# Computing the middle SwiGLU chunks already transposed, with weights stationary and activations moving

A Trainium2 kernel in raw Bass, reviewed for correctness before it was run.

## The reference

~~~python
import jax
import jax.numpy as jnp
from jax import lax
import numpy as np
D_MODEL = 1024
BATCH = 1
SEQ = 256
DEPTH = 2
N_HEADS = 16
HEAD_DIM = D_MODEL // N_HEADS
ROPE_DIM = HEAD_DIM // 4
ROPE_THETA = 500000.0
NSA_KV_HEADS = 4
NSA_GROUP = N_HEADS // NSA_KV_HEADS
CMP_BLOCK = 32
CMP_STRIDE = 16
CMP_HIDDEN = 256
SEL_BLOCK = 64
SEL_TOPK = 16
WINDOW = 512
NSA_Q_CHUNK = 128
NSA_Q_DIM = N_HEADS * HEAD_DIM
NSA_KV_DIM = NSA_KV_HEADS * HEAD_DIM
NSA_IN = NSA_Q_DIM + 6 * NSA_KV_DIM + 3 * N_HEADS
MOBA_BLOCK = 256
MOBA_TOPK = 3
MOBA_Q_CHUNK = 64
D_FF = -(-8 * D_MODEL // (3 * 256)) * 256
ALPHA = (2 * DEPTH) ** 0.25
BETA = (8 * DEPTH) ** -0.25
N_NSA = (DEPTH + 1) // 2
N_MOBA = DEPTH // 2
LN_EPS = 1e-5
LARGE = 1e30
kernel_name = 'hybrid_nsa_moba_deepnorm'
def rope_partial(x, pos):
    inv = ROPE_THETA ** (-jnp.arange(0, ROPE_DIM, 2, dtype=jnp.float32) / ROPE_DIM)
    ang = pos.astype(jnp.float32)[..., None] * inv
    cos = jnp.cos(ang)[:, :, None, :]
    sin = jnp.sin(ang)[:, :, None, :]
    xr = x[..., :ROPE_DIM].astype(jnp.float32)
    x1, x2 = xr[..., :ROPE_DIM // 2], xr[..., ROPE_DIM // 2:]
    rot = jnp.concatenate([x1 * cos - x2 * sin, x2 * cos + x1 * sin], axis=-1).astype(x.dtype)
    return jnp.concatenate([rot, x[..., ROPE_DIM:]], axis=-1)
def masked_softmax(s, mask):
    return jax.nn.softmax(jnp.where(mask, s, -LARGE), axis=-1)
def layer_norm(x, g, b):
    xf = x.astype(jnp.float32)
    mu = jnp.mean(xf, axis=-1, keepdims=True)
    var = jnp.mean(jnp.square(xf - mu), axis=-1, keepdims=True)
    y = (xf - mu) * lax.rsqrt(var + LN_EPS)
    return (y * g + b).astype(x.dtype)
def compress(k, pos_emb, w1, w2):
    B, S, G, hd = k.shape
    n_cmp = (S - CMP_BLOCK) // CMP_STRIDE + 1
    idx = jnp.arange(n_cmp)[:, None] * CMP_STRIDE + jnp.arange(CMP_BLOCK)[None, :]
    blocks = k[:, idx] + pos_emb[None, None, :, None, :]
    blocks = blocks.transpose(0, 3, 1, 2, 4).reshape(B, G, n_cmp, CMP_BLOCK * hd)
    return jax.nn.gelu(blocks @ w1) @ w2
def nsa_mixer(h, pos, w_in, w_o, ck_pos, ck_w1, ck_w2, cv_pos, cv_w1, cv_w2):
    B, S, _ = h.shape
    G, R, hd, CH = NSA_KV_HEADS, NSA_GROUP, HEAD_DIM, NSA_Q_CHUNK
    proj = h @ w_in
    q = rope_partial(proj[..., :NSA_Q_DIM].reshape(B, S, N_HEADS, hd), pos).reshape(B, S, G, R, hd)
    kv = proj[..., NSA_Q_DIM:NSA_Q_DIM + 6 * NSA_KV_DIM].reshape(B, S, 6, G, hd)
    gates = jax.nn.sigmoid(proj[..., NSA_Q_DIM + 6 * NSA_KV_DIM:].astype(jnp.float32)).reshape(B, S, G, R, 3)
    k_cmp = rope_partial(kv[:, :, 0], pos)
    v_cmp = kv[:, :, 1]
    k_sel = rope_partial(kv[:, :, 2], pos)
    v_sel = kv[:, :, 3]
    k_win = rope_partial(kv[:, :, 4], pos)
    v_win = kv[:, :, 5]
    kc = compress(k_cmp, ck_pos, ck_w1, ck_w2)
    vc = compress(v_cmp, cv_pos, cv_w1, cv_w2)
    n_cmp = kc.shape[2]
    cmp_start = jnp.arange(n_cmp) * CMP_STRIDE
    cmp_end = cmp_start + CMP_BLOCK - 1
    n_sel = S // SEL_BLOCK
    n_top = min(SEL_TOPK, n_sel)
    sel_ids = jnp.arange(n_sel)
    sel_start = sel_ids * SEL_BLOCK
    lo = jnp.maximum(cmp_start[:, None], sel_start[None, :])
    hi = jnp.minimum(cmp_end[:, None], sel_start[None, :] + SEL_BLOCK - 1)
    overlap = jnp.clip(hi - lo + 1, 0, None).astype(jnp.float32) / CMP_STRIDE
    ks_blk = k_sel.reshape(B, n_sel, SEL_BLOCK, G, hd).transpose(0, 3, 1, 2, 4)
    vs_blk = v_sel.reshape(B, n_sel, SEL_BLOCK, G, hd).transpose(0, 3, 1, 2, 4)
    kw_pad = jnp.pad(k_win, ((0, 0), (WINDOW, 0), (0, 0), (0, 0)))
    vw_pad = jnp.pad(v_win, ((0, 0), (WINDOW, 0), (0, 0), (0, 0)))
    scale = HEAD_DIM ** -0.5
    b_ix = jnp.arange(B)[:, None, None, None]
    g_ix = jnp.arange(G)[None, :, None, None]
    def step(c):
        qs = c * CH
        tq = qs + jnp.arange(CH)
        qc = lax.dynamic_slice_in_dim(q, qs, CH, axis=1)
        gc = lax.dynamic_slice_in_dim(gates, qs, CH, axis=1)
        s = jnp.einsum('bqgrd,bgnd->bgrqn', qc, kc).astype(jnp.float32) * scale
        m = cmp_end[None, :] <= tq[:, None]
        p_cmp = masked_softmax(s, m) * jnp.any(m, axis=-1)[:, None]
        o_cmp = jnp.einsum('bgrqn,bgnd->bqgrd', p_cmp.astype(vc.dtype), vc)
        imp = jnp.einsum('bgrqn,nj->bgqj', p_cmp, overlap)
        blk = tq // SEL_BLOCK
        causal = sel_start[None, :] <= tq[:, None]
        forced = (sel_ids[None, :] == 0) | (sel_ids[None, :] == blk[:, None]) | (sel_ids[None, :] == blk[:, None] - 1)
        score = jnp.where(forced, LARGE, jnp.where(causal, imp, -LARGE))
        _, sel = lax.top_k(score, n_top)
        kg = ks_blk[b_ix, g_ix, sel].reshape(B, G, CH, n_top * SEL_BLOCK, hd)
        vg = vs_blk[b_ix, g_ix, sel].reshape(B, G, CH, n_top * SEL_BLOCK, hd)
        kpos = sel[..., None] * SEL_BLOCK + jnp.arange(SEL_BLOCK)
        msel = (kpos <= tq[:, None, None]).reshape(B, G, 1, CH, n_top * SEL_BLOCK)
        s = jnp.einsum('bqgrd,bgqkd->bgrqk', qc, kg).astype(jnp.float32) * scale
        p = masked_softmax(s, msel)
        o_sel = jnp.einsum('bgrqk,bgqkd->bqgrd', p.astype(vg.dtype), vg)
        kwc = lax.dynamic_slice_in_dim(kw_pad, qs, CH + WINDOW, axis=1)
        vwc = lax.dynamic_slice_in_dim(vw_pad, qs, CH + WINDOW, axis=1)
        kpos_w = qs - WINDOW + jnp.arange(CH + WINDOW)
        dist = tq[:, None] - kpos_w[None, :]
        mw = (kpos_w[None, :] >= 0) & (dist >= 0) & (dist < WINDOW)
        s = jnp.einsum('bqgrd,bkgd->bgrqk', qc, kwc).astype(jnp.float32) * scale
        p = masked_softmax(s, mw)
        o_win = jnp.einsum('bgrqk,bkgd->bqgrd', p.astype(vwc.dtype), vwc)
        o = gc[..., 0:1] * o_cmp + gc[..., 1:2] * o_sel + gc[..., 2:3] * o_win
        return o.reshape(B, CH, NSA_Q_DIM).astype(h.dtype)
    out = lax.map(step, jnp.arange(S // CH))
    out = out.transpose(1, 0, 2, 3).reshape(B, S, NSA_Q_DIM)
    return out @ w_o
def moba_mixer(h, pos, w_in, w_o):
    B, S, _ = h.shape
    H, hd, CH, BLK = N_HEADS, HEAD_DIM, MOBA_Q_CHUNK, MOBA_BLOCK
    proj = h @ w_in
    q = rope_partial(proj[..., :D_MODEL].reshape(B, S, H, hd), pos)
    k = rope_partial(proj[..., D_MODEL:2 * D_MODEL].reshape(B, S, H, hd), pos)
    v = proj[..., 2 * D_MODEL:].reshape(B, S, H, hd)
    n_blk = -(-S // BLK)
    pad = n_blk * BLK - S
    kb = jnp.pad(k, ((0, 0), (0, pad), (0, 0), (0, 0))).reshape(B, n_blk, BLK, H, hd).transpose(0, 3, 1, 2, 4)
    vb = jnp.pad(v, ((0, 0), (0, pad), (0, 0), (0, 0))).reshape(B, n_blk, BLK, H, hd).transpose(0, 3, 1, 2, 4)
    kmean = jnp.mean(kb.astype(jnp.float32), axis=3)
    k_eff = min(MOBA_TOPK, max(n_blk - 1, 1))
    scale = HEAD_DIM ** -0.5
    b_ix = jnp.arange(B)[:, None, None, None]
    h_ix = jnp.arange(H)[None, :, None, None]
    blk_ids = jnp.arange(n_blk)
    def step(c):
        qs = c * CH
        tq = qs + jnp.arange(CH)
        cur = qs // BLK
        qc = lax.dynamic_slice_in_dim(q, qs, CH, axis=1)
        gate = jnp.einsum('bqhd,bhnd->bhqn', qc.astype(jnp.float32), kmean)
        gate = jnp.where(blk_ids < cur, gate, -LARGE)
        _, sel = lax.top_k(gate, k_eff)
        valid = sel < cur
        kg = kb[b_ix, h_ix, sel].reshape(B, H, CH, k_eff * BLK, hd)
        vg = vb[b_ix, h_ix, sel].reshape(B, H, CH, k_eff * BLK, hd)
        msel = jnp.broadcast_to(valid[..., None], valid.shape + (BLK,)).reshape(B, H, CH, k_eff * BLK)
        k_own = lax.dynamic_index_in_dim(kb, cur, axis=2, keepdims=False)
        v_own = lax.dynamic_index_in_dim(vb, cur, axis=2, keepdims=False)
        own_pos = cur * BLK + jnp.arange(BLK)
        mown = jnp.broadcast_to(own_pos[None, :] <= tq[:, None], (B, H, CH, BLK))
        s_sel = jnp.einsum('bqhd,bhqkd->bhqk', qc, kg).astype(jnp.float32) * scale
        s_own = jnp.einsum('bqhd,bhkd->bhqk', qc, k_own).astype(jnp.float32) * scale
        p = masked_softmax(jnp.concatenate([s_sel, s_own], axis=-1), jnp.concatenate([msel, mown], axis=-1))
        p = p.astype(vg.dtype)
        o = (jnp.einsum('bhqk,bhqkd->bqhd', p[..., :k_eff * BLK], vg)
             + jnp.einsum('bhqk,bhkd->bqhd', p[..., k_eff * BLK:], v_own))
        return o.reshape(B, CH, D_MODEL).astype(h.dtype)
    out = lax.map(step, jnp.arange(S // CH))
    out = out.transpose(1, 0, 2, 3).reshape(B, S, D_MODEL)
    return out @ w_o
def swiglu(h, wg, wu, wd):
    return (jax.nn.silu(h @ wg) * (h @ wu)) @ wd
def setup_inputs(seed: int = 0) -> dict:
    key = jax.random.key(seed)
    ks = jax.random.split(key, 20)
    def nrm(k, shape, s):
        return jax.random.normal(k, shape, jnp.float32) * s
    x = nrm(ks[0], (BATCH, SEQ, D_MODEL), 1.0)
    positions = jnp.broadcast_to(jnp.arange(SEQ, dtype=jnp.int32)[None, :], (BATCH, SEQ))
    nsa_col = np.ones((NSA_IN,), np.float32)
    for m in (1, 3, 5):
        s0 = NSA_Q_DIM + m * NSA_KV_DIM
        nsa_col[s0:s0 + NSA_KV_DIM] = BETA
    nsa_w_in = nrm(ks[1], (N_NSA, D_MODEL, NSA_IN), D_MODEL ** -0.5) * jnp.asarray(nsa_col)
    nsa_w_o = nrm(ks[2], (N_NSA, NSA_Q_DIM, D_MODEL), BETA * NSA_Q_DIM ** -0.5)
    nsa_ck_pos = nrm(ks[3], (N_NSA, CMP_BLOCK, HEAD_DIM), 0.02)
    nsa_ck_w1 = nrm(ks[4], (N_NSA, CMP_BLOCK * HEAD_DIM, CMP_HIDDEN), (CMP_BLOCK * HEAD_DIM) ** -0.5)
    nsa_ck_w2 = nrm(ks[5], (N_NSA, CMP_HIDDEN, HEAD_DIM), CMP_HIDDEN ** -0.5)
    nsa_cv_pos = nrm(ks[6], (N_NSA, CMP_BLOCK, HEAD_DIM), 0.02)
    nsa_cv_w1 = nrm(ks[7], (N_NSA, CMP_BLOCK * HEAD_DIM, CMP_HIDDEN), (CMP_BLOCK * HEAD_DIM) ** -0.5)
    nsa_cv_w2 = nrm(ks[8], (N_NSA, CMP_HIDDEN, HEAD_DIM), CMP_HIDDEN ** -0.5)
    moba_col = np.ones((3 * D_MODEL,), np.float32)
    moba_col[2 * D_MODEL:] = BETA
    moba_w_in = nrm(ks[9], (N_MOBA, D_MODEL, 3 * D_MODEL), D_MODEL ** -0.5) * jnp.asarray(moba_col)
    moba_w_o = nrm(ks[10], (N_MOBA, D_MODEL, D_MODEL), BETA * D_MODEL ** -0.5)
    ffn_wg = nrm(ks[11], (DEPTH, D_MODEL, D_FF), D_MODEL ** -0.5)
    ffn_wu = nrm(ks[12], (DEPTH, D_MODEL, D_FF), D_MODEL ** -0.5)
    ffn_wd = nrm(ks[13], (DEPTH, D_FF, D_MODEL), BETA * D_FF ** -0.5)
    ln1_g = 1.0 + nrm(ks[14], (DEPTH, D_MODEL), 0.02)
    ln1_b = nrm(ks[15], (DEPTH, D_MODEL), 0.02)
    ln2_g = 1.0 + nrm(ks[16], (DEPTH, D_MODEL), 0.02)
    ln2_b = nrm(ks[17], (DEPTH, D_MODEL), 0.02)
    return {'x': x, 'positions': positions,
            'nsa_w_in': nsa_w_in, 'nsa_w_o': nsa_w_o,
            'nsa_ck_pos': nsa_ck_pos, 'nsa_ck_w1': nsa_ck_w1, 'nsa_ck_w2': nsa_ck_w2,
            'nsa_cv_pos': nsa_cv_pos, 'nsa_cv_w1': nsa_cv_w1, 'nsa_cv_w2': nsa_cv_w2,
            'moba_w_in': moba_w_in, 'moba_w_o': moba_w_o,
            'ffn_wg': ffn_wg, 'ffn_wu': ffn_wu, 'ffn_wd': ffn_wd,
            'ln1_g': ln1_g, 'ln1_b': ln1_b, 'ln2_g': ln2_g, 'ln2_b': ln2_b}
def reference(x, positions, nsa_w_in, nsa_w_o, nsa_ck_pos, nsa_ck_w1, nsa_ck_w2,
              nsa_cv_pos, nsa_cv_w1, nsa_cv_w2, moba_w_in, moba_w_o,
              ffn_wg, ffn_wu, ffn_wd, ln1_g, ln1_b, ln2_g, ln2_b):
    for i in range(DEPTH):
        j = i // 2
        if i % 2 == 0:
            a = nsa_mixer(x, positions, nsa_w_in[j], nsa_w_o[j], nsa_ck_pos[j], nsa_ck_w1[j],
                          nsa_ck_w2[j], nsa_cv_pos[j], nsa_cv_w1[j], nsa_cv_w2[j])
        else:
            a = moba_mixer(x, positions, moba_w_in[j], moba_w_o[j])
        x = layer_norm(ALPHA * x + a, ln1_g[i], ln1_b[i])
        f = swiglu(x, ffn_wg[i], ffn_wu[i], ffn_wd[i])
        x = layer_norm(ALPHA * x + f, ln2_g[i], ln2_b[i])
    return x
_drawn_inputs = setup_inputs
def setup_inputs(seed=0):
    import zlib
    import numpy as np
    out = dict(_drawn_inputs(seed))
    spreads = {}
    factors = {'nsa_ck_pos': 32.116, 'nsa_ck_w1': 5.706, 'nsa_ck_w2': 5.522, 'nsa_cv_pos': 28.62}
    for name, (base, spread) in spreads.items():
        noise = np.random.default_rng([zlib.crc32(name.encode()), seed]).standard_normal(out[name].shape)
        drawn = base * np.exp(spread * noise) if base else spread * noise
        out[name] = jnp.asarray(drawn.astype(out[name].dtype))
    for name, factor in factors.items():
        out[name] = (out[name] * factor).astype(out[name].dtype)
    return out
~~~

## The kernel before

This version passed the check below.

Parts that the change does not touch are left out, as marked.

~~~python
import math
from contextlib import ExitStack
import numpy as np
import concourse.bass as bass
from concourse import mybir
S = 256
D = 1024
HD = 64
NH = 16
KV = 4
HALF = 2
P = 128
KT = D // P
FF = 2816
FC = 256
NFC = FF // FC
CB = 32
CS = 16
NCMP = (S - CB) // CS + 1
HID = 256
ROPE = HD // 4
THETA = 500000.0
ALPHA = (2 * 2) ** 0.25
EPS = 1e-5
SCALE = HD ** -0.5
NEG = -1e30
UNIT = 2048
SLOTS = 3
NSA_CHUNKS = 5
MOBA_CHUNKS = 6
U_NSA = 0
U_WO0 = U_NSA + 2 * NSA_CHUNKS
U_FF0 = U_WO0 + 4
U_MOBA = U_FF0 + 3 * NFC
U_WO1 = U_MOBA + 2 * MOBA_CHUNKS
U_FF1 = U_WO1 + 4
UNITS = U_FF1 + 3 * NFC
NSA_JOBS = 16
MOBA_JOBS = 8
JOBS = NSA_JOBS + MOBA_JOBS
def build(nc, x_rows, x_cols, stream, w_gates, w1, w2, cpos, positions, norms, out):
# ... lines 42 to 45 left out
    ALU = mybir.AluOpType
    ACT = mybir.ActivationFunctionType
    AX = mybir.AxisListType
    with ExitStack() as ctx:
        def sb(name, shape, dt=f32):
            return ctx.enter_context(nc.sbuf_tensor(name, shape, dt))
        def sem(name):
            return ctx.enter_context(nc.semaphore(name))
# ... lines 54 to 114 left out
        ps = ctx.enter_context(nc.psum_tensor("ps", [P, 8, 512], f32))
# ... lines 116 to 164 left out
        pv_done = sem("pv_done")
        silu_ready = sem("silu_ready")
        first_sums = sem("first_sums")
        first_silu = sem("first_silu")
        first_h = sem("first_h")
        h_ready = sem("h_ready")
        hT_done = sem("hT_done")
        h_hi_ready = sem("h_hi_ready")
        h_lo_ready = sem("h_lo_ready")
        sums_done = sem("sums_done")
        var_ready = sem("var_ready")
        rstd_ready = sem("rstd_ready")
        x_ready = sem("x_ready")
        xT_done = sem("xT_done")
        v_step = sem("v_step")
        g_step = sem("g_step")
        stored = sem("stored")
        block = ctx.enter_context(nc.Block())
        SMALL = 6
        A_X, A_O0, A_N0, A_N1, A_O1 = 4, 12, 16, 20, 28
        KC, VC, Q0, Q1, KS, KW, MQ0, MQ1, MK0, MK1 = range(10)
        X_QUARTERS = ((0, 0), (1, 0), (0, 1), (1, 1))
        def nsa_job(i):
            t, branch = i // 2, i % 2
            s = branch * KV + t // 2
            return t, s, (128 * s + 64, 128 * s), branch == 0, branch == 1
        def moba_job(i):
            return i, i, (192 * i, 192 * i + 64), True, True
        NSA = dict(jobs=NSA_JOBS, job=nsa_job, j0=0, a0=A_X, u=U_WO0)
        MOBA = dict(jobs=MOBA_JOBS, job=moba_job, j0=NSA_JOBS, a0=A_N1, u=U_WO1)
        MOBA_BANKS = [0, 2, 0, 2, 6, 6]
        SUM_BANK = [0, 4, 0, 4]
        acc_flat = ps[:, :, :].rearrange("p b n -> p (b n)")
        x_cols_raw = twice[:, :, :, :, :].rearrange("p h g t d -> p h (g t d)")
        def x_quarter(of, q):
            half, part = X_QUARTERS[q]
            return of[:, half, 512 * part:512 * (part + 1)]
        a_hi_flat = a_hi[:, :, :, :].rearrange("p h k r -> p h (k r)")
        a_lo_flat = a_lo[:, :, :, :].rearrange("p h k r -> p h (k r)")
        set_ps = ps[:, 4:6, :].rearrange("p b (t r) -> p (b t) r", r=S)
        hT_ps = ps[:, 2, :].rearrange("p (h t r) -> p h t r", h=HALF, t=2)
        def out_ps(t):
            return ps[:, 6 + t % 2, 0:S].rearrange("p (h r) -> p h r", h=HALF)
        win_ps = ps[:, 2:4, :].rearrange("p b (t r) -> p (b t) r", r=S)
        def set_target(k, lo, hi):
            if k in (Q0, Q1, MQ0, MQ1):
                i = k % 2 if k >= MQ0 else k - Q0
                return qT[lo:hi, 4 * i:4 * i + 4, :]
            i = (k - KS) if k < MQ0 else k - MK0
            return kz[lo:hi, 4 * i:4 * i + 4, lo // HD, :]
        @block.sync
        def _(sp):
            def load_x(q):
                sp.dma_start(x_quarter(x_cols_raw, q), x_quarter(x_cols, q)).then_inc(xT_in[q], 16)
            def load_half(u, part):
                at = slice(UNIT // 2 * part, UNIT // 2 * (part + 1))
                sp.dma_start(raw[:, u, at], stream[u, :, at]).then_inc(first_in[u] if part == 0 else raw_in[u], 16)
            load_x(0)
            load_half(0, 0)
            load_x(1)
            load_half(0, 1)
            load_x(2)
            load_half(1, 0)
            load_x(3)
            load_half(1, 1)
            sp.dma_start(pos_i[:, :], positions).then_inc(small_in, 16)
            sp.dma_start(wg_raw[:, :, :], w_gates).then_inc(small_in, 16)
            sp.dma_start(cpos_sb[:, :, :], cpos).then_inc(small_in, 16)
            sp.dma_start(w2k_sb[:, :, 0, :], w2[:, 0, :, :]).then_inc(small_in, 16)
            sp.dma_start(w2k_sb[:, :, 1, :], w2[:, 0, :, :]).then_inc(small_in, 16)
            sp.dma_start(w2v_sb[:, :, :], w2[:, 1, :, :]).then_inc(small_in, 16)
            sp.dma_start(raw[:, 2, :], stream[2]).then_inc(raw_in[2], 16)
            with sp.Fori(1, UNITS // SLOTS) as t:
                for s in range(SLOTS):
                    sp.wait_ge(lo_ready, (t - 1) * SLOTS + s + 1)
                    unit = stream[bass.ds(t * SLOTS + s, 1), :, :].rearrange("a p n -> (a p) n")
                    sp.dma_start(raw[:, s, :], unit).then_inc(raw_in[s], 16)
            for part in range(4):
                sp.wait_ge(x_ready, 12 + part + 1)
                half, at = part // 2, slice(512 * (part % 2), 512 * (part % 2 + 1))
                sp.dma_start(out[half, :, at], x[:, half, at]).then_inc(stored, 16)
            sp.wait_ge(stored, 16 * 4)
# ... lines 247 to 306 left out
        def _(act):
            units = [0]
            def copy(dst, src, scale=1.0):
                return nc.scalar.activation(dst, src, ACT.Copy, scale=scale)
            def round_unit(s, arrived, used):
                act.wait_ge(raw_in[s], arrived)
                if used is not None:
                    act.wait_ge(w_used, used)
                copy(w_hi[:, s, :], raw[:, s, :]).then_inc(hi_ready, 1)
            def round_to(end):
                for u in range(units[0], end):
                    round_unit(u % SLOTS, 16 * (u // SLOTS + 1), u - SLOTS + 1 if u >= SLOTS else None)
                units[0] = max(units[0], end)
            def write_twice(b, lo, hi):
                for t in range(2):
                    last = copy(twice[:, :, lo:hi, t, :],
                                rows[:, b, :, HD * lo:HD * hi].rearrange("p h (g d) -> p h g d", d=HD))
                return last
            def copy_set(k):
                act.wait_ge(turned, k + 1)
                if k == Q0:
                    act.wait_ge(consts, 2)
                copy(set_target(k, 0, HD), (win_ps if k == KW else set_ps)[0:HD]).then_inc(set_a, 1)
            act.wait_ge(warm, 1)
            copy(cmp_stat[:, 3, 0:1], minus_half[:, :])
            def x_hi(q):
                act.wait_ge(xT_in[q], 16)
                copy(x_quarter(a_hi_flat, q), x_quarter(x_cols_raw, q)).then_inc(a_hi_ready, 1)
            def half_hi(u, part):
                at = slice(UNIT // 2 * part, UNIT // 2 * (part + 1))
                if part == 0:
                    act.wait_ge(first_in[u], 16)
                else:
                    act.wait_ge(raw_in[u], 16)
                copy(w_hi[:, u, at], raw[:, u, at]).then_inc(first_hi if part == 0 else hi_ready, 1)
            x_hi(0)
            half_hi(0, 0)
# ... lines 344 to 357 left out
            act.wait_ge(small_in, 16 * SMALL)
            copy(wg_hi[:, :, :], wg_raw[:, :, :]).then_inc(wg_hi_ready, 1)
            round_to(4)
            load_w1(1)
            act.wait_ge(w_used, 2)
            copy(rows[:, 0, :, :], ps[:, 0:2, :]).then_inc(evac, 1)
            round_to(5)
            load_w1(2)
# ... lines 366 to 375 left out
            load_w1(3)
            act.wait_ge(w_used, 4)
            copy(rows[:, 1, :, :], ps[:, 2:4, :], SCALE).then_inc(evac, 1)
            round_to(8)
            act.wait_ge(w_used, 6)
            copy(rows[:, 0, :, :], ps[:, 0:2, :], SCALE).then_inc(evac, 1)
            copy_set(Q0)
            round_to(9)
# ... lines 384 to 386 left out
            act.wait_ge(hidT_done, 1)
            copy(hidT[:, :, :, :, 0:NCMP].rearrange("p k m g n -> p (k m) g n"),
                 ps[:, 6, 0:256].rearrange("p (a c) -> p a c", c=64)[:, :, 0:KV * NCMP]
                 .rearrange("p a (g n) -> p a g n", n=NCMP)).then_inc(hid_ready, 1)
            round_to(10)
            act.wait_ge(w_used, 8)
            copy(rows[:, 1, :, :], ps[:, 2:4, :]).then_inc(evac, 1)
            copy_set(Q1)
            act.wait_ge(roped, 4)
# ... lines 396 to 402 left out
            act.wait_ge(e_cmpT_done, 1)
            copy(e_cmpT, ps[:, 1, :].rearrange("p (b h r) -> p b h r", b=2, h=HALF)).then_inc(e_cmpT_ready, 1)
            act.dma_start(x[:, :, :], x_rows).then_inc(x_in, 16)
            def attend(jobs, job, j0, a0, u, evacuate_values):
# ... lines 407 to 420 left out
                def outputs_hi(i):
                    act.wait_ge(pv_done, j0 + i + 1)
                    t = job(i)[0]
                    copy(a_hi[:, :, t, :], out_ps(t)).then_inc(a_hi_ready, 1)
                exp(0)
                exp(1)
                round_to(u + 2)
                evacuate_values()
                for i in range(jobs):
                    if i >= 2 and job(i - 2)[4]:
                        outputs_hi(i - 2)
                    if i == jobs - 2:
                        round_to(u + 3)
                    act.wait_ge(pT_done, j0 + i + 1)
                    if i >= 2:
                        act.wait_ge(pv_done, j0 + i - 1)
                    copy(probsT[:, i % 2, 0:512], ps[:, 4, :]).then_inc(pT_ready_a, 1)
                    if i + 2 < jobs:
                        exp(i + 2)
                round_to(u + 4)
                for i in range(jobs - 2, jobs):
                    if job(i)[4]:
                        outputs_hi(i)
            def norm_hi(l, u):
                round_to(u + 2)
                for half in range(HALF):
                    for part in range(2):
                        act.wait_ge(xT_done, 4 * l + 2 * half + part + 1)
                        copy(a_hi[:, half, 4 * part:4 * part + 4, :],
                             ps[:, 4 - SUM_BANK[l] + 2 * half + part, :].rearrange("p (k r) -> p k r", k=4)
                             ).then_inc(a_hi_ready, 1)
                    if half == 0:
                        round_to(u + 3)
            def ffn(u0, c0):
                def silu_of(c, whole):
                    act.wait_ge(w_used, whole)
                    nc.scalar.activation(silu[:, :, :], ps[:, 0:2, 0:FC], ACT.Silu).then_inc(silu_ready, 1)
                def hidden_hi(c, hi=h_hi):
                    act.wait_ge(hT_done, c0 + c + 1)
                    copy(hi[:, :, :, :], hT_ps).then_inc(h_hi_ready, 1)
                def round_in(c, j):
                    round_unit((u0 + j) % SLOTS, ((u0 + j) // SLOTS + 1) * 16 + c * 16, 3 * c + (u0 + j - 2))
                act.wait_ge(first_sums, u0 // U_FF1 + 1)
                nc.scalar.activation(silu[:, 0, :], ps[:, 0, 0:FC], ACT.Silu).then_inc(first_silu, 1)
                act.wait_ge(w_used, u0 + 2)
                nc.scalar.activation(silu[:, 1, :], ps[:, 1, 0:FC], ACT.Silu).then_inc(silu_ready, 1)
                round_to(u0 + 4)
                hidden_hi(0)
                round_to(u0 + 5)
                with act.Fori(1, NFC - 1) as c:
                    round_in(c, 2)
                    silu_of(c, 3 * c + (u0 + 1))
                    round_in(c, 3)
                    hidden_hi(c)
                    round_in(c, 4)
                units[0] = u0 + 3 * (NFC - 1) + 2
                c = NFC - 1
                round_to(u0 + 3 * c + 3)
                silu_of(c, u0 + 3 * c + 1)
                hidden_hi(c, last_hi)
                round_to(min(UNITS, u0 + 3 * c + 5))
            def nsa_values():
                act.wait_ge(w_used, U_WO0)
                act.wait_ge(v_zero, 1)
                copy(values[:, :, 0:1024].rearrange("p h (n t d) -> p h n t d", t=2, d=HD)[:, :, :, 1, :],
                     ps[:, 6:8, :].rearrange("p h (n d) -> p h n d", d=HD)).then_inc(evac, 1)
            def moba_values(n):
                act.wait_ge(w_used, U_MOBA + 2 * (4 + n) + 2)
                tiles = values[:, :, 768 * n:768 * (n + 1)].rearrange("p h (t c) -> p h t c", c=192)
                sums_of = ps[:, 6:8, :].rearrange("p h (t j d) -> p h t j d", j=2, d=HD)
                for j in range(2):
                    last = copy(tiles[:, :, :, 128 * j:128 * j + HD], sums_of[:, :, :, j, :])
                last.then_inc(evac, 1)
            attend(**NSA, evacuate_values=nsa_values)
            norm_hi(0, U_FF0)
            ffn(U_FF0, 0)
            norm_hi(1, U_MOBA)
            for n in range(MOBA_CHUNKS - 1):
                if 2 <= n:
                    copy_set(MQ0 + n - 2)
                round_to(min(U_MOBA + 2 * n + 4, U_WO1))
                act.wait_ge(w_used, U_MOBA + 2 * n + 2)
                b = n % 2
                if n in (2, 3):
                    act.wait_ge(turned, MQ0 + n - 1)
                if n < 4:
                    copy(rows[:, b, :, :], ps[:, 2 * b:2 * b + 2, :], SCALE if n < 2 else 1.0).then_inc(evac, 1)
                else:
                    act.wait_ge(v_zero, 2)
                    moba_values(0)
# ... lines 511 to 513 left out
            attend(**MOBA, evacuate_values=lambda: moba_values(1))
            norm_hi(2, U_FF1)
            ffn(U_FF1, NFC)
        @block.vector
        def _(dve):
# ... lines 519 to 524 left out
            def step(ins):
                steps[0] += 1
                ins.then_inc(v_step, 1)
                return steps[0]
            def minus(dst, a, b):
                return nc.vector.tensor_tensor(dst, a, b, ALU.subtract)
            def rest_of_unit(s, rounded):
                dve.wait_ge(hi_ready, rounded)
                minus(w_lo[:, s, :], raw[:, s, :], w_hi[:, s, :].bitcast(f32)).then_inc(lo_ready, 1)
            def rest_to(end):
                for u in range(units[0], end):
                    rest_of_unit(u % SLOTS, u + 1)
                units[0] = max(units[0], end)
            def rotate(b, chunks, count, heads):
                dve.wait_ge(evac, chunks)
                r = rows[:, b, :, 0:heads * HD].rearrange("p h (n d) -> p h n d", d=HD)
                t, u = turn[:, 0, :, 0:heads, :], turn[:, 1, :, 0:heads, :]
                def wide(table, lo, hi):
                    return table[:, :, lo:hi].unsqueeze(2).to_broadcast([P, HALF, heads, hi - lo])
                nc.vector.tensor_tensor(t, r[:, :, :, 0:16], wide(cos2, 0, 16), ALU.mult)
                nc.vector.tensor_tensor(u[:, :, :, 0:8], r[:, :, :, 8:16], wide(sin2, 0, 8), ALU.mult)
                link(nc.vector.tensor_tensor(u[:, :, :, 8:16], r[:, :, :, 0:8], wide(sin2, 8, 16), ALU.mult))
                nc.vector.tensor_tensor(r[:, :, :, 0:16], t, u, ALU.add).then_inc(roped, 1)
                dve.wait_ge(roped, count)
            def copy_set(k):
                dve.wait_ge(turned, k + 1)
# ... lines 551 to 555 left out
            def half_lo(u, part):
                at = slice(UNIT // 2 * part, UNIT // 2 * (part + 1))
                dve.wait_ge(first_hi if part == 0 else hi_ready, u + 1)
                minus(w_lo[:, u, at], raw[:, u, at],
                      w_hi[:, u, at].bitcast(f32)).then_inc(first_lo if part == 0 else lo_ready, 1)
            x_lo(0)
            half_lo(0, 0)
# ... lines 563 to 576 left out
            ROUND = 1.5 * 2.0 ** 23
# ... lines 578 to 585 left out
            LIMIT = 3.1415925
            nc.vector.tensor_scalar(ang[:, 1], ang[:, 0], LIMIT, -LIMIT, ALU.min, ALU.max).then_inc(angles_ready, 1)
            rest_to(3)
            dve.wait_ge(wg_hi_ready, 1)
            minus(wg_lo[:, :, :], wg_raw[:, :, :], wg_hi[:, :, :].bitcast(f32)).then_inc(wg_lo_ready, 1)
            dve.wait_ge(sincos_ready, 1)
            nc.vector.tensor_copy(cos2[:, :, 0:8], ang[:, 2, :, 8:16])
# ... lines 593 to 646 left out
            nc.vector.tensor_tensor(e_cmp[:, :, :, :], e_cmp[:, :, :, :], by_head[:, 0].unsqueeze(3).to_broadcast([P, HALF, NH, 16]),
                                    ALU.mult).then_inc(e_cmp_scaled, 1)
            copy_set(KS)
            copy_set(KW)
            rest_to(U_WO0 + 2)
            def attend(jobs, job, j0, a0, u):
# ... lines 653 to 675 left out
                def outputs_lo(i):
                    t = job(i)[0]
                    dve.wait_ge(a_hi_ready, a0 + t + 1)
                    minus(a_lo[:, :, t, :], out_ps(t), a_hi[:, :, t, :].bitcast(f32)).then_inc(a_lo_ready, 1)
                row_maxima(0)
                row_maxima(1)
# ... lines 682 to 700 left out
            def norm(l, u, a0):
                def quarter_sums(half, part):
                    if half == 1 and (part == 1 or l % 2 == 0):
                        dve.wait_ge(w_used, u - 1 + part)
                    else:
                        dve.wait_ge(sums_done, 5 * (l // 2) + 2 * (l % 2) + 2 * half + part + 1)
                def add_residual(half, part):
                    at = slice(512 * part, 512 * (part + 1))
                    quarter_sums(half, part)
                    return step(nc.vector.scalar_tensor_tensor(x[:, half, at], x[:, half, at], ALPHA,
                                                               ps[:, SUM_BANK[l] + 2 * half + part, :], ALU.mult, ALU.add))
                def quarter_statistics(half, part):
                    dve.wait_ge(v_step, add_residual(half, part))
# ... lines 714 to 718 left out
                def finish(half):
                    for part in range(2):
                        at = slice(512 * part, 512 * (part + 1))
                        last = step(nc.vector.scalar_tensor_tensor(x[:, half, at], x[:, half, at], mean_var[:, l, half, 0:1],
                                                                   gain[:, 0, at], ALU.subtract, ALU.mult))
                    dve.wait_ge(rstd_ready, 2 * l + half + 1)
                    dve.wait_ge(v_step, last)
                    for part in range(2):
                        at = slice(512 * part, 512 * (part + 1))
                        nc.vector.scalar_tensor_tensor(x[:, half, at], x[:, half, at], rstd[:, l, half:half + 1],
                                                       gain[:, 1, at], ALU.mult, ALU.add).then_inc(x_ready, 1)
                def columns_lo(half, part):
                    dve.wait_ge(a_hi_ready, a0 + 2 * half + part + 1)
                    minus(a_lo[:, half, 4 * part:4 * part + 4, :],
                          ps[:, 4 - SUM_BANK[l] + 2 * half + part, :].rearrange("p (k r) -> p k r", k=4),
                          a_hi[:, half, 4 * part:4 * part + 4, :].bitcast(f32)).then_inc(a_lo_ready, 1)
                dve.wait_ge(gain_in, 32 * (l + 1))
                if l == 0:
                    dve.wait_ge(x_in, 16)
                quarter_statistics(0, 0)
                last_quarter_statistics(0)
                finish(0)
                if l < 3:
                    rest_to(u + 1)
                quarter_statistics(1, 0)
                if l < 3:
                    columns_lo(0, 0)
                    columns_lo(0, 1)
                    rest_to(u + 2)
                last_quarter_statistics(1)
                finish(1)
                if l < 3:
                    columns_lo(1, 0)
                    columns_lo(1, 1)
            def ffn(u0, c0):
                def hidden(c):
                    dve.wait_ge(silu_ready, c0 + c + 1)
                    nc.vector.tensor_tensor(h_rows[:, :, :], silu[:, :, :], ps[:, 0:2, FC:2 * FC],
                                            ALU.mult).then_inc(h_ready, 1)
                def hidden_lo(c, hi=h_hi, lo=h_lo):
                    dve.wait_ge(h_hi_ready, c0 + c + 1)
                    minus(lo[:, :, :, :], hT_ps, hi[:, :, :, :].bitcast(f32)).then_inc(h_lo_ready, 1)
                def rest_in(c, j):
                    rest_of_unit((u0 + j) % SLOTS, 3 * c + (u0 + j + 1))
                dve.wait_ge(first_silu, u0 // U_FF1 + 1)
                nc.vector.tensor_tensor(h_rows[:, 0, :], silu[:, 0, :], ps[:, 0, FC:2 * FC], ALU.mult).then_inc(first_h, 1)
                dve.wait_ge(silu_ready, c0 + 1)
                nc.vector.tensor_tensor(h_rows[:, 1, :], silu[:, 1, :], ps[:, 1, FC:2 * FC], ALU.mult).then_inc(h_ready, 1)
                rest_to(u0 + 4)
                hidden_lo(0)
                rest_to(u0 + 5)
                with dve.Fori(1, NFC - 1) as c:
                    rest_in(c, 2)
                    hidden(c)
                    rest_in(c, 3)
                    hidden_lo(c)
                    rest_in(c, 4)
                units[0] = u0 + 3 * (NFC - 1) + 2
                c = NFC - 1
                rest_to(u0 + 3 * c + 3)
                hidden(c)
                hidden_lo(c, last_hi, last_lo)
                rest_to(min(UNITS, u0 + 3 * c + 4))
            attend(**NSA)
            norm(0, U_FF0, A_O0)
            rest_to(U_FF0 + 3)
            ffn(U_FF0, 0)
            rest_to(U_MOBA + 1)
            norm(1, U_MOBA, A_N0)
            rest_to(U_MOBA + 3)
            for n in range(MOBA_CHUNKS - 1):
                if 2 <= n:
                    copy_set(MQ0 + n - 2)
                rest_to(min(U_MOBA + 2 * n + 4, U_WO1))
                if n < 4:
                    rotate(n % 2, NSA_CHUNKS + n + 1, NSA_CHUNKS - 1 + n + 1, 8)
                rest_to(min(U_MOBA + 2 * n + 5, U_WO1))
            copy_set(MK1)
            rest_to(U_WO1)
            attend(**MOBA)
            norm(2, U_FF1, A_O1)
            rest_to(U_FF1 + 3)
            ffn(U_FF1, NFC)
            norm(3, UNITS, None)
        @block.tensor
        def _(pe):
            def product(dst, hi, lo, m_hi, m_lo, start, stop):
                nc.tensor.matmul(dst, hi, m_hi, start=start, stop=False)
                nc.tensor.matmul(dst, hi, m_lo, start=False, stop=False)
                return nc.tensor.matmul(dst, lo, m_hi, start=False, stop=stop)
            def rows_by_weights(u, unit, half, bank, tiles=range(4)):
                s = u % SLOTS
                for k in tiles:
                    at = slice(512 * k, 512 * (k + 1))
                    kt = 4 * unit + k
                    last = product(ps[:, bank, :], a_hi[:, half, kt, :], a_lo[:, half, kt, :],
                                   w_hi[:, s, at], w_lo[:, s, at], start=kt == 0, stop=kt == KT - 1)
                return last
            def one_unit(u, unit, banks, halves=(0, 1), count=None):
                pe.wait_ge(lo_ready, (u if count is None else count) + unit + 1)
                for half in halves:
                    last = rows_by_weights(u + unit, unit, half, banks[half])
                if 1 in halves:
                    last.then_inc(w_used, 1)
            def chunk(u, banks, count=None):
                for unit in range(2):
                    one_unit(u, unit, banks, count=count)
            def turn_x(l, half):
                for part in range(2):
# ... lines 828 to 832 left out
            def first_chunk(u, ready, l):
                for half in range(HALF):
                    if half == 1:
                        turn_x(l, half)
                    for unit in range(2):
                        pe.wait_ge(a_lo_ready, ready + 2 * half + unit + 1)
                        pe.wait_ge(lo_ready, u + unit + 1)
                        last = rows_by_weights(u + unit, unit, half, half)
                        if half == 1:
                            last.then_inc(w_used, 1)
                    if half == 0 and l % 2 == 0:
                        last.then_inc(first_sums, 1)
            def set_free(k):
# ... lines 846 to 860 left out
            for u in range(2):
                for part, split in ((0, first_lo), (1, lo_ready)):
                    pe.wait_ge(split, u + 1)
                    for half in range(HALF):
                        pe.wait_ge(a_lo_ready, 2 * u + half + 1)
                        last = rows_by_weights(u, u, half, half, tiles=range(2 * part, 2 * part + 2))
                last.then_inc(w_used, 1)
            one_unit(2, 0, (2, 3))
            pe.wait_ge(wg_lo_ready, 1)
# ... lines 870 to 957 left out
            def weigh_values(job, j0, i, a0):
# ... lines 959 to 961 left out
                pe.wait_ge(pT_ready_v, j0 + i + 1)
                if t >= 2 and first:
                    pe.wait_ge(a_lo_ready, a0 + t - 1)
                dst = ps[:, 6 + t % 2, 0:S]
                if j0 == 0 and first:
                    nc.tensor.matmul(dst, vcz[:, t // 4, 2 * (t % 4):2 * (t % 4) + 2, :].rearrange("p n d -> p (n d)"),
                                     e_cmpT[:, t // 4, :, :].rearrange("p h r -> p (h r)"), start=True, stop=False)
                for h in range(2):
                    c = slice(cols[h], cols[h] + P)
                    nc.tensor.matmul(dst, values[:, 0, c], probsT[:, b, S * h:S * (h + 1)],
                                     start=j0 > 0 and h == 0, stop=False)
                    last = nc.tensor.matmul(dst[:, P:S], values[:, 1, c], probsT[:, b, 512 + P * h:512 + P * (h + 1)],
                                            start=False, stop=last_one and h == 1)
                last.then_inc(pv_done, 1)
            def attend(jobs, job, j0, a0, u):
                for i in range(jobs):
                    if i + 2 < jobs:
                        scores(job, j0, i + 2)
                    else:
                        if i == jobs - 2:
                            pe.wait_ge(lo_ready, u + 1)
                            pe.wait_ge(a_lo_ready, a0 + 4)
                            pe.wait_ge(p_ready, j0 + jobs - 1)
                        half = i - (jobs - 2)
                        last = rows_by_weights(u, 0, half, 2 * half)
                        if half == 1:
                            last.then_inc(w_used, 1)
                    turn_probs(j0 + i)
                    if i == 1:
# ... lines 991 to 996 left out
            def output_weights(u, a0, l):
                for half in range(HALF):
                    for unit, tiles, c in ((1, 0, 1), (2, 1, 0), (3, 1, 1)):
                        pe.wait_ge(lo_ready, u + unit + 1)
                        if unit == 2:
                            pe.wait_ge(a_lo_ready, a0 + 8)
                        if unit == 3 and half == 1:
                            turn_x(l, 0)
                        last = rows_by_weights(u + unit, tiles, half, 2 * half + c)
                        if half == 1:
                            last.then_inc(w_used, 1)
                        elif unit > 1:
                            last.then_inc(sums_done, 1)
            def ffn(u0, c0, ready, l):
                def down_part(s, half, k, hi, lo, start, stop, c):
                    at = slice(1024 * k + 512 * c, 1024 * k + 512 * (c + 1))
                    return product(ps[:, 4 + 2 * half + c, :], hi[:, half, k, :], lo[:, half, k, :],
                                   w_hi[:, s, at], w_lo[:, s, at], start=start, stop=stop)
                def down(s, start):
                    for half in range(HALF):
                        for k in range(2):
                            for c in range(2):
                                last = down_part(s, half, k, h_hi, h_lo, start and k == 0, False, c)
                    last.then_inc(w_used, 1)
                def turn_hidden(c):
                    pe.wait_ge(h_ready, c0 + c + 1)
                    for half in range(HALF):
                        for t in range(2):
                            last = nc.tensor.transpose(hT_ps[:, half, t, :], h_rows[:, half, P * t:P * (t + 1)], ident[:, :])
                    last.then_inc(hT_done, 1)
                def step(c):
                    chunk(u0 + 2, (0, 1), count=3 * c + (u0 - 1))
                    pe.wait_ge(h_lo_ready, c0 + c)
                    pe.wait_ge(lo_ready, 3 * c + (u0 + 2))
                    down((u0 + 1) % SLOTS, False)
                    turn_hidden(c)
                first_chunk(u0, ready, l)
                pe.wait_ge(lo_ready, u0 + 3)
                pe.wait_ge(first_h, u0 // U_FF1 + 1)
                rows_by_weights(u0 + 2, 0, 0, 0)
                turn_hidden(0)
                rows_by_weights(u0 + 2, 0, 1, 1).then_inc(w_used, 1)
                pe.wait_ge(lo_ready, u0 + 4)
                for half in range(HALF):
                    last = rows_by_weights(u0 + 3, 1, half, half)
                last.then_inc(w_used, 1)
                pe.wait_ge(h_lo_ready, c0 + 1)
                pe.wait_ge(lo_ready, u0 + 5)
                down((u0 + 4) % SLOTS, True)
                turn_hidden(1)
                with pe.Fori(2, NFC - 1) as c:
                    step(c)
                c = NFC - 1
                s_before, s_last = (u0 + 3 * c + 1) % SLOTS, (u0 + 3 * c + 2) % SLOTS
                chunk(u0 + 3 * c - 1, (0, 1))
                pe.wait_ge(h_lo_ready, c0 + c)
                pe.wait_ge(lo_ready, u0 + 3 * c + 2)
                for cols in range(2):
                    down_part(s_before, 0, 0, h_hi, h_lo, False, False, cols)
                turn_hidden(c)
                for cols in range(2):
                    down_part(s_before, 0, 1, h_hi, h_lo, False, False, cols)
                pe.wait_ge(h_lo_ready, c0 + NFC)
                pe.wait_ge(lo_ready, u0 + 3 * NFC)
                for cols in range(2):
                    for k in range(2):
                        last = down_part(s_last, 0, k, last_hi, last_lo, False, k == 1, cols)
                    last.then_inc(sums_done, 1)
                for k in range(2):
                    for cols in range(2):
                        last = down_part(s_before, 1, k, h_hi, h_lo, False, False, cols)
                last.then_inc(w_used, 1)
                for cols in range(2):
                    for k in range(2):
                        last = down_part(s_last, 1, k, last_hi, last_lo, False, k == 1, cols)
                    last.then_inc(sums_done if cols == 0 else w_used, 1)
                if l + 1 < 3:
                    turn_x(l + 1, 0)
            one_unit(8, 1, (6, 7), halves=(0,))
            pe.wait_ge(e_cmp_scaled, 1)
            for hb in range(2):
                for half in range(HALF):
                    at = P * (2 * hb + half)
                    last = nc.tensor.transpose(ps[:, 1, at:at + P],
                                               e_cmp[:, half, 8 * hb:8 * hb + 8, :].rearrange("p n c -> p (n c)"), ident[:, :])
# ... lines 1082 to 1091 left out
            for n in range(MOBA_CHUNKS - 1):
                if n == 0:
                    first_chunk(U_MOBA, A_N0, 1)
                else:
                    if n >= 2:
                        pe.wait_ge(evac, NSA_CHUNKS + n - 1)
                    b = MOBA_BANKS[n]
                    chunk(U_MOBA + 2 * n, (b, b + 1))
                if 1 <= n:
                    pe.wait_ge(roped, NSA_CHUNKS - 1 + n)
# ... lines 1102 to 1105 left out
            pe.wait_ge(evac, NSA_CHUNKS + 5)
            chunk(U_MOBA + 2 * 5, (6, 7))
            set_free(MK1 + 1)
            attend(**MOBA)
            output_weights(U_WO1, A_N1, 2)
            ffn(U_FF1, NFC, A_O1, 2)
def _unit(block):
    return block.reshape(-1, P, block.shape[-1]).transpose(1, 0, 2).reshape(P, -1)
def _columns(w, lo, hi):
    return [_unit(w[512 * i:512 * (i + 1), lo:hi]) for i in range(2)]
def _output(w):
    cols = [_columns(w, 512 * c, 512 * (c + 1)) for c in range(2)]
# ... lines 1118 to 1127 left out
def kernel(x, positions, nsa_w_in, nsa_w_o, nsa_ck_pos, nsa_ck_w1, nsa_ck_w2, nsa_cv_pos, nsa_cv_w1, nsa_cv_w2,
# ... lines 1129 to 1161 left out
    for name, value in arrays.items():
        arrays[name] = np.ascontiguousarray(value)
        ins[name] = nc.dram_tensor(name, arrays[name].shape, mybir.dt.from_np(arrays[name].dtype),
                                   kind="ExternalInput").ap()
    out = nc.dram_tensor("out", [HALF, P, D], mybir.dt.float32, kind="ExternalOutput").ap()
# ... lines 1167 to 1171 left out
~~~

## The change

For FFN chunks 2 to 9 the gate and up projections are produced with the hidden columns on partitions, by making the weight tile stationary and streaming both token halves past it. The product of SiLU(gate) and up then already has the layout the down projection needs, so the four PE transposes per chunk and the PSUM round trip through `hT_ps` are dropped. ScalarE and VectorE split `h_columns` straight from SBUF into `h_hi` and `h_lo`. Chunks 0, 1 and 10 keep the row form and their transposes, so `hT_done` now advances by `TURNS = 3` per FFN.

~~~diff
--- before.py
+++ after.py
@@ -202,8 +202,10 @@
         a_hi_flat = a_hi[:, :, :, :].rearrange("p h k r -> p h (k r)")
         a_lo_flat = a_lo[:, :, :, :].rearrange("p h k r -> p h (k r)")
         set_ps = ps[:, 4:6, :].rearrange("p b (t r) -> p (b t) r", r=S)
         hT_ps = ps[:, 2, :].rearrange("p (h t r) -> p h t r", h=HALF, t=2)
+        h_columns = h_rows.rearrange("p t (h r) -> p t h r", h=HALF)
+        TURNS = 3
         def out_ps(t):
             return ps[:, 6 + t % 2, 0:S].rearrange("p (h r) -> p h r", h=HALF)
         win_ps = ps[:, 2:4, :].rearrange("p b (t r) -> p (b t) r", r=S)
         def set_target(k, lo, hi):
@@ -454,31 +456,44 @@
             def ffn(u0, c0):
                 def silu_of(c, whole):
                     act.wait_ge(w_used, whole)
                     nc.scalar.activation(silu[:, :, :], ps[:, 0:2, 0:FC], ACT.Silu).then_inc(silu_ready, 1)
-                def hidden_hi(c, hi=h_hi):
-                    act.wait_ge(hT_done, c0 + c + 1)
+                def silu_columns(c):
+                    act.wait_ge(w_used, 3 * c + (u0 + 1))
+                    nc.scalar.activation(silu[:, :, :], ps[:, 0, :].rearrange("p (t r) -> p t r", t=2),
+                                         ACT.Silu).then_inc(silu_ready, 1)
+                def hidden_hi(turned_hidden, hi=h_hi):
+                    act.wait_ge(hT_done, turned_hidden)
                     copy(hi[:, :, :, :], hT_ps).then_inc(h_hi_ready, 1)
+                def columns_hi(c):
+                    act.wait_ge(h_ready, c0 + c + 1)
+                    act.wait_ge(w_used, 3 * c + (u0 + 2))
+                    copy(h_hi[:, :, :, :].rearrange("p h t r -> p t h r"), h_columns).then_inc(h_hi_ready, 1)
                 def round_in(c, j):
                     round_unit((u0 + j) % SLOTS, ((u0 + j) // SLOTS + 1) * 16 + c * 16, 3 * c + (u0 + j - 2))
                 act.wait_ge(first_sums, u0 // U_FF1 + 1)
                 nc.scalar.activation(silu[:, 0, :], ps[:, 0, 0:FC], ACT.Silu).then_inc(first_silu, 1)
                 act.wait_ge(w_used, u0 + 2)
                 nc.scalar.activation(silu[:, 1, :], ps[:, 1, 0:FC], ACT.Silu).then_inc(silu_ready, 1)
                 round_to(u0 + 4)
-                hidden_hi(0)
+                hidden_hi(TURNS * (u0 // U_FF1) + 1)
                 round_to(u0 + 5)
-                with act.Fori(1, NFC - 1) as c:
+                round_in(1, 2)
+                silu_of(1, u0 + 4)
+                round_in(1, 3)
+                hidden_hi(TURNS * (u0 // U_FF1) + 2)
+                round_in(1, 4)
+                with act.Fori(2, NFC - 1) as c:
                     round_in(c, 2)
-                    silu_of(c, 3 * c + (u0 + 1))
+                    silu_columns(c)
                     round_in(c, 3)
-                    hidden_hi(c)
+                    columns_hi(c)
                     round_in(c, 4)
                 units[0] = u0 + 3 * (NFC - 1) + 2
                 c = NFC - 1
                 round_to(u0 + 3 * c + 3)
                 silu_of(c, u0 + 3 * c + 1)
-                hidden_hi(c, last_hi)
+                hidden_hi(TURNS * (u0 // U_FF1) + 3, last_hi)
                 round_to(min(UNITS, u0 + 3 * c + 5))
             def nsa_values():
                 act.wait_ge(w_used, U_WO0)
                 act.wait_ge(v_zero, 1)
@@ -754,8 +769,17 @@
                 def hidden(c):
                     dve.wait_ge(silu_ready, c0 + c + 1)
                     nc.vector.tensor_tensor(h_rows[:, :, :], silu[:, :, :], ps[:, 0:2, FC:2 * FC],
                                             ALU.mult).then_inc(h_ready, 1)
+                def hidden_columns(c):
+                    dve.wait_ge(silu_ready, c0 + c + 1)
+                    nc.vector.tensor_tensor(h_columns, silu[:, :, :].rearrange("p t (h r) -> p t h r", h=HALF),
+                                            ps[:, 1, :].rearrange("p (t h r) -> p t h r", t=2, h=HALF),
+                                            ALU.mult).then_inc(h_ready, 1)
+                def columns_lo(c):
+                    dve.wait_ge(h_hi_ready, c0 + c + 1)
+                    minus(h_lo[:, :, :, :].rearrange("p h t r -> p t h r"), h_columns,
+                          h_hi[:, :, :, :].rearrange("p h t r -> p t h r").bitcast(f32)).then_inc(h_lo_ready, 1)
                 def hidden_lo(c, hi=h_hi, lo=h_lo):
                     dve.wait_ge(h_hi_ready, c0 + c + 1)
                     minus(lo[:, :, :, :], hT_ps, hi[:, :, :, :].bitcast(f32)).then_inc(h_lo_ready, 1)
                 def rest_in(c, j):
@@ -766,13 +790,18 @@
                 nc.vector.tensor_tensor(h_rows[:, 1, :], silu[:, 1, :], ps[:, 1, FC:2 * FC], ALU.mult).then_inc(h_ready, 1)
                 rest_to(u0 + 4)
                 hidden_lo(0)
                 rest_to(u0 + 5)
-                with dve.Fori(1, NFC - 1) as c:
+                rest_in(1, 2)
+                hidden(1)
+                rest_in(1, 3)
+                hidden_lo(1)
+                rest_in(1, 4)
+                with dve.Fori(2, NFC - 1) as c:
                     rest_in(c, 2)
-                    hidden(c)
+                    hidden_columns(c)
                     rest_in(c, 3)
-                    hidden_lo(c)
+                    columns_lo(c)
                     rest_in(c, 4)
                 units[0] = u0 + 3 * (NFC - 1) + 2
                 c = NFC - 1
                 rest_to(u0 + 3 * c + 3)
@@ -1023,14 +1052,26 @@
                     for half in range(HALF):
                         for t in range(2):
                             last = nc.tensor.transpose(hT_ps[:, half, t, :], h_rows[:, half, P * t:P * (t + 1)], ident[:, :])
                     last.then_inc(hT_done, 1)
+                def columns_by_weights(u, unit):
+                    s = u % SLOTS
+                    for k in range(4):
+                        kt = 4 * unit + k
+                        for j in range(4):
+                            at = slice(512 * k + P * j, 512 * k + P * (j + 1))
+                            last = product(ps[:, j // 2, S * (j % 2):S * (j % 2 + 1)], w_hi[:, s, at], w_lo[:, s, at],
+                                           a_hi[:, :, kt, :], a_lo[:, :, kt, :], start=kt == 0 and j % 2 == 0,
+                                           stop=kt == KT - 1 and j % 2 == 1)
+                    last.then_inc(w_used, 1)
                 def step(c):
-                    chunk(u0 + 2, (0, 1), count=3 * c + (u0 - 1))
+                    pe.wait_ge(h_ready, c0 + c)
+                    for unit in range(2):
+                        pe.wait_ge(lo_ready, 3 * c + (u0 + unit))
+                        columns_by_weights(u0 + 2 + unit, unit)
                     pe.wait_ge(h_lo_ready, c0 + c)
                     pe.wait_ge(lo_ready, 3 * c + (u0 + 2))
                     down((u0 + 1) % SLOTS, False)
-                    turn_hidden(c)
                 first_chunk(u0, ready, l)
                 pe.wait_ge(lo_ready, u0 + 3)
                 pe.wait_ge(first_h, u0 // U_FF1 + 1)
                 rows_by_weights(u0 + 2, 0, 0, 0)
@@ -1047,8 +1088,9 @@
                 with pe.Fori(2, NFC - 1) as c:
                     step(c)
                 c = NFC - 1
                 s_before, s_last = (u0 + 3 * c + 1) % SLOTS, (u0 + 3 * c + 2) % SLOTS
+                pe.wait_ge(h_ready, c0 + c)
                 chunk(u0 + 3 * c - 1, (0, 1))
                 pe.wait_ge(h_lo_ready, c0 + c)
                 pe.wait_ge(lo_ready, u0 + 3 * c + 2)
                 for cols in range(2):
~~~

## The check

The check is the build for the chip, then a run in the instruction-level simulator with its race detector on. The run must end, and the outputs must be finite and agree with the reference within bounds. The ways it can end:

A. it passes
B. a data race: two accesses to the same memory (SBUF, PSUM or DRAM) that nothing orders, a PSUM bank conflict among them
C. a semaphore race: a wait that different increments can meet, or an increment or clear that is not ordered with a wait and can change what the wait sees
D. deadlock or hang: instructions wait on each other for ever, whether the build finds the cycle, the simulator stops, or the run times out
E. NaN or inf turns up in an output or on the way
F. wrong values: finite, but they differ from the reference by more than the check allows
G. a read of memory that was never written or still holds another tile's data, or an access out of bounds
H. the build refuses the kernel: no space, an operand or instruction that the hardware rules do not allow, or a check of the builder such as low-precision accumulation
I. the chip stops the program with an error

## The review, before the run

**Banks 0 and 1, PE against ScalarE and VectorE.** The old order came from `turn_hidden(c)`, which waited on `h_ready` before the next chunk. The loop now has `pe.wait_ge(h_ready, c0 + c)` ahead of chunk c. That value needs the product of chunk c-1, which itself follows `silu_ready`, so both readers are done. Chunk 10 returns to rows and has the same wait before `chunk(u0 + 3 * c - 1, (0, 1))`. While the readers work, PE runs `down` in banks 4 to 7. Safe.

**Written bits.** In `columns_by_weights`, j=0 (bank 0) and j=2 (bank 1) start at kt=0 and clear the whole bank. The first matmul of j=1 or j=3 has no start, finds clear bits in columns 256 to 511 and overwrites. The Trainium skill's PSUM page describes this idiom for two groups on disjoint columns. Nothing restarts a bank within a chunk. The j=0 region gets no stop of its own; `weigh_values` already leaves part of its output that way.

**Counts.**
- `hT_done` gets turns 0, 1 and 10. The waits are 1, 2, 3 and then 4, 5, 6, from `TURNS * (u0 // U_FF1) + n`.
- `silu_ready`, `h_ready`, `h_hi_ready` and `h_lo_ready` still rise 11 per FFN: chunk 0, chunk 1 unrolled, eight trips, chunk 10.
- `w_used` still rises 3 per step: two from `columns_by_weights`, one from `down`.
- Chunk c uses units u0+3c-1 and u0+3c. So `lo_ready` at 3c+u0+unit and the silu wait at 3c+u0+1 are exact, and the slots `(u0 + 2 + unit) % 3` match.

**`h_hi` and `h_lo` reuse.** `down` of chunk c-1 is unit u0+3c+1, so its use makes `w_used` u0+3c+2, which is what `columns_hi` waits for. For c=2 that is u0+8, after `down(1)`. `columns_lo` follows through `h_hi_ready`. PE's `down` waits for `h_lo_ready` at c0+c, which covers both operands.

**`h_rows` reuse.** The read in `columns_lo(c)` follows the write in `hidden_columns(c)` through `h_ready`, ScalarE and `h_hi_ready`. The next write follows ScalarE's read because VectorE already waited for that `h_hi_ready`. It follows VectorE's own read in `columns_lo(c-1)` only by VectorE's queue order; no semaphore closes that pair. It is a read followed by a write on one in-order engine, with two `rest_in` subtractions between, so it should be accepted. The transposed read of chunk 1 precedes chunk 2's matmuls on PE, which precede `silu_columns(2)`.

**Deadlock.** On trip c, ScalarE reaches `columns_hi` needing `down(c-1)`. That needs `columns_lo(c-1)` and `rest_in(c-1, 4)`, both earlier in VectorE's stream. PE step c+1 needs `rest_in(c, 2)` and `rest_in(c, 3)`, which come after `round_in` calls that already have their slots. No cycle.

**Layout.** Each unit holds gate 256 then up 256 per k. So j=0,1 are gate tiles in bank 0 and j=2,3 are up tiles in bank 1, with t = j%2 and tokens (h r). `h_hi` viewed as p t h r agrees, and `hi[:, half, k, :]` picks the right tile. Chunk 10 writes `h_rows` as rows again and transposes it into bank 2, whose last readers belong to chunk 1.

**Operand forms.** `columns_lo` uses three free dimensions, as `rotate` does. `hidden_columns` has one PSUM input. Both SBUF inputs of `columns_lo` start at partition 0.

**Numerics.** The same three partial products are summed, with hi and lo swapping sides symmetrically. The split source is now SBUF `h_rows` instead of its transpose.

**Least trusted.** The moving operand `a_hi[:, :, kt, :]` has shape [128, 2, 128] while its output slice is [128, 256]. Elsewhere visible PE operands are flattened first, so a strict shape check would refuse this; equal element counts should suffice. `h_rows.rearrange` without a slice similarly assumes `h_rows` is a view or that its handle has the method.

Chances: A 0.78, B 0.06, C 0.01, D 0.02, E 0.01, F 0.04, G 0.01, H 0.06, I 0.01.

Forecast: A

## The result

The version failed with a data race.

~~~text
RaceCondition: Single-core race (core 0)
WRITE(arena) without proper synchronization with prior op READ(arena) which is DVE instruction #264, but this WRITE is only synchronized with DVE instructions through #263.
Prior Instruction I-1292 : DVE TensorTensor wait:S[h_hi_ready]>=R[DVE_tmp_1283] out=[dt.float32r@h_lo_set:[[512, 128], [128, 2], [256, 2], [1, 128]]] in=[dt.float32@arena_set+6656:[[8192, 128], [1, 512]], dt.float32@h_hi_set:[[512, 128], [128, 2], [256, 2], [1, 128]]] op=AluOpType.subtract  update:S[h_lo_ready]++1
Current Instruction I-1286 : DVE TensorTensor wait:S[silu_ready]>=R[DVE_tmp_1283] out=[dt.float32@arena_set+6656:[[8192, 128], [1, 512]]] in=[dt.float32@arena_set+6144:[[8192, 128], [1, 512]], dt.float32@ps_set+512:[[4096, 128], [1, 512]]] op=AluOpType.mult  update:S[h_ready]++1
~~~

## The repair

A later version passed the same check. Against the failing version:

~~~diff
--- before.py
+++ after.py
@@ -766,18 +766,19 @@
                     columns_lo(1, 0)
                     columns_lo(1, 1)
             def ffn(u0, c0):
                 def hidden(c):
                     dve.wait_ge(silu_ready, c0 + c + 1)
                     nc.vector.tensor_tensor(h_rows[:, :, :], silu[:, :, :], ps[:, 0:2, FC:2 * FC],
                                             ALU.mult).then_inc(h_ready, 1)
                 def hidden_columns(c):
                     dve.wait_ge(silu_ready, c0 + c + 1)
+                    dve.wait_ge(h_lo_ready, c0 + c)
                     nc.vector.tensor_tensor(h_columns, silu[:, :, :].rearrange("p t (h r) -> p t h r", h=HALF),
                                             ps[:, 1, :].rearrange("p (t h r) -> p t h r", t=2, h=HALF),
                                             ALU.mult).then_inc(h_ready, 1)
                 def columns_lo(c):
                     dve.wait_ge(h_hi_ready, c0 + c + 1)
                     minus(h_lo[:, :, :, :].rearrange("p h t r -> p t h r"), h_columns,
                           h_hi[:, :, :, :].rearrange("p h t r -> p t h r").bitcast(f32)).then_inc(h_lo_ready, 1)
                 def hidden_lo(c, hi=h_hi, lo=h_lo):
                     dve.wait_ge(h_hi_ready, c0 + c + 1)
@@ -799,18 +800,19 @@
                 with dve.Fori(2, NFC - 1) as c:
                     rest_in(c, 2)
                     hidden_columns(c)
                     rest_in(c, 3)
                     columns_lo(c)
                     rest_in(c, 4)
                 units[0] = u0 + 3 * (NFC - 1) + 2
                 c = NFC - 1
                 rest_to(u0 + 3 * c + 3)
+                dve.wait_ge(h_lo_ready, c0 + c)
                 hidden(c)
                 hidden_lo(c, last_hi, last_lo)
                 rest_to(min(UNITS, u0 + 3 * c + 4))
             attend(**NSA)
             norm(0, U_FF0, A_O0)
             rest_to(U_FF0 + 3)
             ffn(U_FF0, 0)
             rest_to(U_MOBA + 1)
             norm(1, U_MOBA, A_N0)
~~~

## Which parts matter

Each of these was run through the same check:

- only the part of the repair at lines 775 to 775 (from `nc.vector.tensor_tensor(h_columns, silu[:, :, :].rearrange("p t (h r) `) of the failing version: failed with a data race, as before
- only the part of the repair at lines 808 to 808 (from `hidden(c)`) of the failing version: failed with a data race, as before

## Why

**The two instructions.** In the message, the prior read I-1292 subtracts `h_hi_set` from `arena_set+6656`, writes `h_lo_set` and updates `h_lo_ready`. That is `columns_lo`. The current write I-1286 waits on `silu_ready`, multiplies into the same `arena_set+6656` with `ps_set+512` (bank 1) as an input, and updates `h_ready`. That is `hidden_columns`. So `arena_set+6656` is `h_rows`, seen through `h_columns`. The reader stands after the writer in the loop body, so the read belongs to an earlier trip: `columns_lo(c)` against `hidden_columns(c+1)`.

**What the change introduced.** Before it, `hidden_lo` read the transposed copy in `hT_ps`. The only reader of `h_rows` was the PE transpose, which semaphores order before the next write. The change makes `columns_lo` read `h_rows` on VectorE and adds no wait for that read's completion before the next product.

**Why the order stops at #263.** `hidden_columns(c+1)` waits for `silu_ready`. `silu_columns(c+1)` waits for `w_used` at 3(c+1)+u0+1 = u0+3c+4, which is the second unit of chunk c+1 on PE.

That unit waits for `lo_ready` at 3(c+1)+u0+1 = u0+3c+4. `rest_in(c, 3)` raises it, since unit u0+3c+3 brings `lo_ready` to u0+3c+4. In VectorE's code `rest_in(c, 3)` is the instruction directly before `columns_lo(c)`. This fits the message: the read is #264 and the write is synchronized only through #263.

No other path reaches `columns_lo(c)`:
- PE waits for `h_lo_ready` at c0+c+1 only ahead of `down` in step c+1, after the chunk that releases the SiLU.
- The earlier PE wait on `h_lo_ready`, in step c, is for c0+c and reaches no further than the split of chunk c-1.
- VectorE's own wait in `rest_in(c+1, 2)` is on `hi_ready`, for a rounding that needs `w_used` u0+3c+3 and a load that needs `lo_ready` u0+3c+3. Both rest on VectorE instructions that come before `columns_lo(c)`.

That leaves only VectorE's program order, which the race detector did not accept for this pair.

**The repair.** In `hidden_columns`, `dve.wait_ge(h_lo_ready, c0 + c)` requires c splits of this FFN to be complete, the last being chunk c-1's. That is the read the new product would overwrite. On trip 2 it refers to `hidden_lo(1)`, which reads PSUM, so it is harmless there.

The second wait, before `hidden(c)` at c = 10, closes the same pair at the loop exit. `columns_lo(9)` still reads `h_rows`, and `silu_of` for chunk 10 rests on `lo_ready` u0+31, raised by `rest_in(9, 3)`, again just before that read.

Each wait alone still failed with a data race, so both are needed. The messages of those two runs are not shown, so which pair each reported is inferred. Neither wait can hang, because VectorE raises the awaited value earlier in its own stream.

The waits supply a real completion order, where only queue order stood before. No other part of the change was altered, and the repaired version passed. So the matmul form, the written bits, the `TURNS` counts and the reuse of banks 0 and 1 played no part.

## On a chip

Harm on a chip is not shown and looks unlikely. The Trainium skill's VectorE page measures stale data for a read after a write with nothing between, and says one intervening VectorE instruction removes it; here the pair is a write after a read with two `rest` subtractions between on an in-order queue. No chip run is shown, and that page has no measurement of a write after a read, so this is an inference from the code and the page.

## The review in hindsight

The review found the exact pair and chose the wrong letter. It wrote "no semaphore closes that pair" and then "It is a read followed by a write on one in-order engine, with two `rest_in` subtractions between, so it should be accepted." What was assumed without checking is that the race detector credits queue order within one engine. B was left at 0.06.

Visible code pointed the other way. VectorE waits on semaphores it raises itself: `rotate` ends with `.then_inc(roped, 1)` and `dve.wait_ge(roped, count)`, and `norm` has `dve.wait_ge(v_step, last)`. In these places a kernel that passed the check does not rely on queue order inside VectorE.

The review also had the number needed. It gave the PE wait as `lo_ready` at 3c+u0+unit. Following that back for chunk c+1 ends at `rest_in(c, 3)`, one instruction short of `columns_lo(c)`.

The remaining counts, the layout reading, the written-bits argument and the acceptance of the operand shapes are consistent with the repaired version passing. The "least trusted" place, the shape of the moving operand, was sound. The unclosed pair deserved that title.

## What to carry to other kernels

When a change moves a consumer onto the engine that also produces the buffer, list the write-after-read pair across trips and find the semaphore that closes it. Under this race detector, VectorE's program order did not count for such a pair, even with two other VectorE instructions between. Follow the writer's waits back and note the last instruction of its own engine that they cover; if the reader comes after it, add a wait on the reader's completion. Repeat this at the loop exit: here the wait inside the loop and the one after it each failed alone.
